# A change to a kernel

A Trainium2 kernel in raw Bass. Each change is traced through the code before it is run; then its result is given, and at the end why.

## The inputs

From the reference program:

~~~python
D_MODEL = 1024
BATCH = 1
SEQ = 256
DEPTH = 1
HEAD_DIM = 64
D_MIX = D_MODEL
N_HEADS_A = (D_MIX // 2) // HEAD_DIM
N_KV_A = 2
N_HEADS_B = (D_MIX // 2) // HEAD_DIM
DILATED_CONFIGS = ((128, 1), (512, 4), (2048, 16))
Q_BLOCK = 128
GRID_W = 64
ROPE_THETA = 10000.0
D_FF = 2816
EPS = 1e-6
NEG_INF = -1e30
A_Q = N_HEADS_A * HEAD_DIM
A_KV = N_KV_A * HEAD_DIM
B_QKV = N_HEADS_B * HEAD_DIM
QKV_COLS = A_Q + 2 * A_KV + 3 * B_QKV
QKV_SPLITS = (A_Q, A_Q + A_KV, A_Q + 2 * A_KV, A_Q + 2 * A_KV + B_QKV, A_Q + 2 * A_KV + 2 * B_QKV)
DEPTH_2 = 2
RG_WIDTH = 512
RG_HEADS = 8
RG_HEAD_DIM = RG_WIDTH // RG_HEADS
RG_CONV = 4
RG_C = 8.0
SB_HEADS = 8
SB_HEAD_DIM = 64
SB_WIDTH = SB_HEADS * SB_HEAD_DIM
SB_QBLOCK = 128
AB_IN = 2 * RG_WIDTH + 3 * SB_WIDTH
AB_MIX = RG_WIDTH + SB_WIDTH
S5_WIDTH = 512
S5_GROUP = 16
S5_GROUPS = S5_WIDTH // S5_GROUP
S5_STATE = 64
MOBA_HEADS = 4
MOBA_HEAD_DIM = 128
MOBA_WIDTH = MOBA_HEADS * MOBA_HEAD_DIM
MOBA_BLOCK = 256
MOBA_TOPK = 3
def setup_inputs(seed=0):
    out = dict(first_inputs(seed))
    for name, value in second_inputs(seed + 1).items():
        if name != "x":
            out[name + "_2"] = value
    return out
def setup_inputs(seed=0):
    import zlib
    import numpy as np
    out = dict(_drawn_inputs(seed))
    spreads = {}
    factors = {'ffn1_post_g': 3.761,
     'mix_post_g': 3.157,
     'q_norm_g': 5.809,
     'k_norm_g': 5.641,
     'ffn2_pre_g': 5.547,
     'ffn2_post_g': 7.597,
     'ab_norm_2': 8.0,
     'ab_conv_b_2': 4.82,
     'ab_gate_a_b_2': 29.134,
     'ab_gate_x_b_2': 24.065,
     'cd_norm_2': 124.736,
     'cd_lam_re_2': 64.0,
     'cd_lam_im_2': 37.76,
     'cd_log_dt_2': 45.064,
     'cd_b_re_2': 53.344,
     'cd_b_im_2': 51.032,
     'cd_c_re_2': 54.144,
     'cd_c_im_2': 52.552,
     'cd_glu_b_2': 200.0,
     'ffn_norm_2': 21.382,
     'final_norm_2': 192.588}
    for name, (base, spread) in spreads.items():
        noise = np.random.default_rng([zlib.crc32(name.encode()), seed]).standard_normal(out[name].shape)
        drawn = base * np.exp(spread * noise) if base else spread * noise
        out[name] = __import__('jax').numpy.asarray(drawn.astype(out[name].dtype))
    for name, factor in factors.items():
        out[name] = (out[name] * factor).astype(out[name].dtype)
    return out
~~~

## The kernel

This version passes the check below. Parts that the changes do not touch are left out, as marked.

~~~python
from contextlib import ExitStack
import math
import numpy as np
import concourse.bass as bass
from concourse import mybir
F32 = mybir.dt.float32
F32R = mybir.dt.float32r
ACT = mybir.ActivationFunctionType
ALU = mybir.AluOpType
AX = mybir.AxisListType
P = 128
SEQ = 256
TT = SEQ // P
D = 1024
KC = D // P
FF = 2816
FCH = FF // P
HD = 64
EPS = 1e-6
NEG = -1e30
GU = 2 * KC * P
# ... lines 22 to 24 left out
S5_T = 4
# ... lines 26 to 37 left out
COL_LAM = COL_BX + 4
COL_DSKIP = COL_LAM + 4
# ... lines 40 to 43 left out
COL_SEL = COL_LDT + S5_TILES
COL_HALFPI = COL_SEL + 2
COL_EPS = COL_HALFPI + 1
N_COLS = COL_EPS + 2
MIX_IN = (9, 10, 8)
MIX_OUT = 4
# ... lines 50 to 55 stand in the diff
STICK_Z = (4, 6, 2, 4)
STICK_R = (6, 2, 4, 2)
STICK_OUT = (6, 7, 4, 5)
STREAM = [("ffn", 0), ("mix", 0), ("ffn", 1), ("mix", 1), ("ffn", 2), ("mix", 2), ("ffn", 3)]
def part_base(kind, n):
    at = 0
    for k, m in STREAM:
        if (k, m) == (kind, n):
            return at
        at += FCH if k == "ffn" else MIX_IN[m] + MIX_OUT
    return at
FFN_ITEM = [part_base("ffn", n) for n in range(4)]
# ... lines 68 to 74 stand in the diff
UNITS = [sum(MIX_IN[:m]) + MIX_OUT * m for m in range(4)]
class Step:
    def __init__(self, sem):
        self.sem, self.count = sem, 0
    def mark(self, instruction):
        self.count += 1
        instruction.then_inc(self.sem, 1)
    def done(self, engine):
        engine.wait_ge(self.sem, self.count)
def build(nc, a):
    with ExitStack() as ctx:
# ... lines 86 to 90 left out
        hT = [sb("hT_" + part, [P, KC, SEQ], F32R) for part in ("high", "low")]
        gu_raw = sb("gu_raw", [P, 2, GU])
        dn_raw = sb("dn_raw", [P, 2, D])
        gu = [sb("gu_" + part, [P, 2, GU], F32R) for part in ("high", "low")]
        dn = [sb("dn_" + part, [P, 2, D], F32R) for part in ("high", "low")]
        act_s = [sb("act_" + part, [P, 2, SEQ], F32R) for part in ("high", "low")]
        ffn_s = sb("ffn_s", [P, 4, SEQ])
        sil_s, prod_s = ffn_s[:, 0:2, :], ffn_s[:, 2:4, :]
        gpost = sb("gpost", [P, 2, D])
        ident = sb("ident", [P, P])
# ... lines 101 to 104 left out
        bb_tail = sb("bb", [P, 2, 4 * P])
        small = sb("small", [P, 352])
        stat = sb("stat", [P, 20, 4])
        TABLES = 11008
        chw = sb("chw", [P, 8, SEQ])[:, :, :]
        scratch = sb("scratch", [P, TABLES + 2 * S5_TILES * SEQ])
        ps = ctx.enter_context(nc.psum_tensor("ps", [P, 8 * 512], F32))
        def bank(i, n=1):
            return ps[:, i * 512:(i + n) * 512]
        at, limit = [0], [TABLES + 2 * S5_TILES * SEQ]
        def take(n):
            at[0] += n
            assert at[0] <= limit[0], at[0]
            return scratch[:, at[0] - n:at[0]]
        postw = scratch[:, 0:2 * D].rearrange("p (t n) -> p t n", t=TT)
        wide = scratch[:, TABLES:TABLES + 2 * S5_TILES * SEQ]
# ... lines 121 to 129 left out
        lag = s5in[:, 1024:1536].rearrange("p (c l m) -> p c l m", c=4, l=S5_T)
        rB = scratch[:, TABLES - 2304:TABLES - 2048]
        squares = scratch[:, 5632:5632 + 2048].rearrange("p (k n) -> p k n", k=4)
        at[0] = 2 * D
# ... lines 134 to 150 left out
        at[0] = 0
        pair_probs = take(2 * 1024).rearrange("p (r n) -> p r n", r=2)
        oT = [d.rearrange("p a (b q) -> p (a b) q", q=SEQ) for d in (dn[0][:, :, :], dn[1][:, :, :])]
        at[0], limit[0] = TABLES - 2048, TABLES
# ... lines 155 to 157 left out
        at[0], limit[0] = 0, TABLES - 2048
# ... lines 159 to 162 left out
        after = at[0]
# ... lines 164 to 166 left out
        igate = take(4 * SEQ).rearrange("p (c s) -> p c s", c=4)
        rga = take(4 * SEQ).rearrange("p (c s) -> p c s", c=4)
        zs = wide[:, 5120:8192].rearrange("p (b h s) -> p b h s", b=4, h=2)
        lg = [s5in[:, 768 * k:768 * (k + 1)].rearrange("p (h s) -> p h s", h=2) for k in range(2)]
# ... lines 171 to 177 stand in the diff
        kM = take(4 * SEQ).rearrange("p (c s) -> p c s", c=4)
        vM = take(TT * 512).rearrange("p (t n) -> p t n", t=TT)
        yT = take(4 * SEQ).rearrange("p (c s) -> p c s", c=4)
        after = at[0]
        s5P1, s5P4, mag_row = (take(1024).rearrange("p (q c) -> p q c", q=4) for _ in range(3))
# ... lines 183 to 192 stand in the diff
        qk = {n: small[:, 16 + 8 * k:24 + 8 * k] for k, n in enumerate(["ss", "var", "std", "rinv"])}
        lam = {n: small[:, 48 + 4 * k:52 + 4 * k]
               for k, n in enumerate(["e", "den", "s", "s2", "acc", "pos", "neg8", "pos8"])}
# ... lines 196 to 198 left out
        def col(k, n=1):
            return cols[:, k:k + n]
        def in_time(v):
            return v.rearrange("p (b s) -> p s b", b=S5_T)
# ... lines 203 to 230 left out
        PASSES = ((0, 0), (0, 1), (1, 0))
        def wait_used(engine, g):
            for f in range(4):
                if FFN_ITEM[f] <= g < FFN_ITEM[f] + FCH:
                    engine.wait_ge(s["up_ready"], FCH * f + g - FFN_ITEM[f] + 1)
            for m in range(3):
                if MIX_ITEM[m] <= g < MIX_ITEM[m] + MIX_IN[m] + MIX_OUT:
                    engine.wait_ge(s["proj_done"], UNITS[m] + g - MIX_ITEM[m] + 1)
        def wait_out(engine, p, t):
            if t == 0:
                engine.wait_ge(s["mix_tt0" if p % 2 else "ffn_tt0"], p // 2 + 1)
            elif p % 2 == 0:
                engine.wait_ge(s["down_done"], FCH * (p // 2 + 1))
            else:
                engine.wait_ge(s["proj_done"], UNITS[p // 2 + 1])
        def wait_unit(engine, m, j):
            if m == 0 and j in ROPE_AT:
                engine.wait_ge(s["raw_ready"], ROPE_AT.index(j) + 1)
            elif m == 0:
                engine.wait_ge(s["proj_free"], 1 if j == 5 else 2)
            elif m == 1:
                if j < 8:
# ... lines 253 to 262 stand in the diff
            if r == 2:
                return kTA.unsqueeze(1)
            dst, u = {0: (qT[0], 0), 1: (qT[0], 1), 3: (qT[1], 0), 4: (qT[1], 1), 5: (kTB, 0),
                      6: (kTB, 1)}[r]
            return dst[:, 2 * u:2 * u + 2, :]
        def pair_stat(p, k):
# ... lines 269 to 282 stand in the diff
            for t in range(TT):
                sp_.dma_start(x[:, t, :], a["x"][:, t, :]).then_inc(s["x_loaded%d" % t], 16)
            sp_.dma_start(gu_raw[:, 0, 0:GU // 2], a["wgu"][0, :, 0:GU // 2]).then_inc(s["first_loaded"], 16)
            sp_.dma_start(gu_raw[:, 0, GU // 2:], a["wgu"][0, :, GU // 2:]).then_inc(s["gu_loaded0"], 16)
            def load_gu(g, slot, guard=True):
                if guard:
                    sp_.wait_ge(s["gu_split"], g - 1)
# ... lines 290 to 322 left out
        def _(pe):
# ... lines 324 to 381 left out
            def ffn(f, n):
# ... lines 383 to 389 left out
                        gate_up(h, (base + h) % 2, r * 2 + (base + h), r * 2 + (G0 + h))
                        down(1 - h, r * 2 + (G0 + h - 1))
# ... lines 392 to 398 stand in the diff
                out = bank(v % banks)
                for h in halves:
                    for k in range(KC):
                        if v == 0 and h == 0:
                            wait_hT(n, k)
                        for pw_, px in PASSES:
                            wk = gu[pw_][:, sl, k * SEQ:(k + 1) * SEQ]
                            cut_ = slice(h * P, (h + 1) * P)
                            lhsT, rhs = ((wk[:, cut_], hT[px][:, k, :]) if feature
                                         else (hT[px][:, k, cut_], wk))
                            i = nc.tensor.matmul(out[:, h * SEQ:(h + 1) * SEQ], lhsT, rhs,
                                                 start=(pw_, px, k) == (0, 0, 0),
                                                 stop=(pw_, px, k) == (1, 0, KC - 1))
                if h == 1:
                    i.then_inc(s["proj_done"], 1)
# ... lines 414 to 435 left out
            def pair_transposes(p):
# ... lines 437 to 445 left out
                i.then_inc(s["pt_psum"], 1)
            def pair_values(p):
                pe.wait_ge(s["pt_ready"], p + 1)
                wait_unit(pe, 0, 0 if p < 4 else 5 if p < 6 else 8)
                if p == PAIRS - 1:
                    pe.wait_ge(s["p_ready"], PAIRS)
                elif p:
                    pe.wait_ge(s["o_ready"], p)
                c = p % 4
                for kt in range(TT):
                    for e in range(2):
                        v = (vA[:, kt, 64 * e:64 * e + 64] if p < PAIRS // 2
                             else vB[:, kt, (2 * c + e) * HD:(2 * c + e + 1) * HD])
                        i = nc.tensor.matmul(pair_bank(p)[64 * e:64 * e + 64, 0:SEQ], v,
# ... lines 460 to 534 stand in the diff
            transposes(1)
            for v in range(3):
                project(0, v, 1, False)
# ... lines 538 to 694 left out
            i.then_inc(s["lag_psum"], 1)
            project(2, 2, 5, True)
            wait_unit(pe, 2, 1)
            pe.wait_ge(s["lag_ready"], 1)
            pe.wait_ge(s["rB_ready"], 5)
            for c in range(4):
                for part in range(2):
                    for b in range(S5_T):
                        for q in range(4):
                            r0 = slice(32 * q, 32 * q + 32)
                            i = nc.tensor.matmul(
                                bank(4 + q)[:, part * SEQ + c * S5_C:part * SEQ + (c + 1) * S5_C],
# ... lines 707 to 724 stand in the diff
                            j = 4 * c + q
                            i = nc.tensor.matmul(
                                out[32 * q:32 * q + 32, b * S5_C + 1:(b + 1) * S5_C],
# ... lines 728 to 744 stand in the diff
        def _(act):
            step = Step(s["act_step"])
            act.dma_start(ident[:, :], a["ident"]).then_inc(s["ident_loaded"], 16)
            act.dma_start(cols[:, :], a["cols"]).then_inc(s["early_loaded"], 16)
            def first_constants():
# ... lines 750 to 753 left out
                for name, dst in (("biasB", biasB[:, :, :]), ("axial", axial[:, :, :, :]),
                                  ("qkg", qkg[:, :, :]), ("rope_b", rope_b[:, :, :, :, :])):
                    act.dma_start(dst, a[name]).then_inc(s["late_loaded"], 16)
            def first_exps():
                act.wait_ge(s["s5c_loaded"], 16)
                step.mark(nc.scalar.activation(lam["e"], col(COL_LAM, 4), ACT.Abs))
                nc.scalar.activation(s5s["dt"], col(COL_LDT, S5_TILES), ACT.Exp).then_inc(s["exp_dt"], 1)
                nc.scalar.activation(s5c[:, 2, :], s5c[:, 2, :], ACT.Exp).then_inc(s["exp_dt"], 1)
                step.done(act)
                nc.scalar.activation(lam["e"], lam["e"], ACT.Exp, scale=-1.0).then_inc(s["lam_e"], 1)
            def gu_high(g):
                if g == 0:
                    act.wait_ge(gu_loaded[0], loaded(0))
                    nc.scalar.activation(gu[0][:, 0, GU // 2:], gu_raw[:, 0, GU // 2:], ACT.Copy) \
                      .then_inc(s["gu_high"], 1)
                    return
                if g >= 2:
                    wait_used(act, g - 2)
                act.wait_ge(gu_loaded[g % 2], loaded(g))
                nc.scalar.activation(gu[0][:, g % 2, :], gu_raw[:, g % 2, :], ACT.Copy) \
                  .then_inc(s["gu_high"], 1)
# ... lines 775 to 805 left out
            def ffn(f, side={}):
                base, G0 = FFN_ITEM[f], FCH * f
                def step_of(i, r=None):
                    plain, arrived = during(i, r)
                    h, static = i % 2, r is None
                    sl = (base + i) % 2
# ... lines 812 to 845 left out
                    first = i + 2
# ... lines 847 to 853 stand in the diff
                for u in range(MIX_OUT - 1):
                    gu_high(MIX_ITEM[m] + MIX_IN[m] + u + 2)
            def post(p):
                c = 1.0 if p % 2 else 4.0
                warm_sqrt()
                for t in range(TT):
                    wait_out(act, p, t)
                    for half in range(2):
# ... lines 862 to 864 left out
                        nc.scalar.activation(squares[:, k, :], bank(k), ACT.Square,
                                             accum_out=st["pss"][:, k:k + 1]).then_inc(s["psq_done"], 1)
                        act.wait_ge(s["psq_done"], 4 * p + k + 1)
                        if half == 0:
                            step.mark(nc.scalar.activation(
                                st["pmean0"][:, t:t + 1], st["pss"][:, k:k + 1], ACT.Identity,
                                scale=c / D, bias=col(COL_EPS + (p % 2 == 0))))
                    step.done(act)
# ... lines 873 to 904 stand in the diff
            act.wait_ge(s["first_loaded"], 16)
            nc.scalar.activation(gu[0][:, 0, 0:GU // 2], gu_raw[:, 0, 0:GU // 2], ACT.Copy) \
# ... lines 907 to 927 left out
            def rope_raw(k):
# ... lines 929 to 933 left out
                src = bank(v % 2).rearrange("p (t n) -> p t n", t=TT)
                if k == 0:
                    act.wait_ge(s["rinv_ready"], 4)
                for t in range(TT):
                    if r == 2:
                        nc.scalar.activation(vA[:, t, :], src[:, t, P:2 * P], ACT.Copy,
                                             scale=st["rinv"][:, t:t + 1])
                    i = nc.scalar.activation(raw[:, k % 2, t * w:(t + 1) * w], src[:, t, 0:w], ACT.Copy,
                                             scale=st["rinv"][:, t:t + 1])
# ... lines 943 to 1130 left out
            for c in range(4):
                act.wait_ge(s["rg_y"], c + 1)
                nc.scalar.activation(oT[0][:, c, :], xc[:, c, :], ACT.Copy).then_inc(s["rg_high"], 1)
# ... lines 1134 to 1146 left out
            act.dma_start(glu, a["glu"]).then_inc(s["cd_loaded"], 16)
            dn_high_first(2)
            ffn(2)
            warm_sqrt()
# ... lines 1151 to 1184 stand in the diff
            norm_out(6)
            gu_high(FFN_ITEM[3] + 1)
# ... lines 1187 to 1192 left out
        def _(dve):
            step = Step(s["dve_step"])
            def gu_low(g):
                if g == 0:
                    dve.wait_ge(s["gu_high"], 1)
                    nc.vector.tensor_tensor(gu[1][:, 0, GU // 2:], gu_raw[:, 0, GU // 2:],
                                            gu[0][:, 0, GU // 2:], ALU.subtract).then_inc(s["gu_split"], 1)
                    return
                dve.wait_ge(s["gu_high"], g + 1)
                nc.vector.tensor_tensor(gu[1][:, g % 2, :], gu_raw[:, g % 2, :], gu[0][:, g % 2, :],
                                        ALU.subtract).then_inc(s["gu_split"], 1)
# ... lines 1204 to 1210 left out
            def low_of(c, src, name, value, done, dst=hT):
                dve.wait_ge(s[name], value)
                nc.vector.tensor_tensor(dst[1][:, c, :], src, dst[0][:, c, :], ALU.subtract) \
                  .then_inc(s[done], 1)
# ... lines 1215 to 1292 left out
            def post_normed(p):
# ... lines 1294 to 1303 left out
                for t in range(TT):
# ... lines 1305 to 1309 left out
                    for half in range(2):
                        hs = halves[half]
                        nc.vector.scalar_tensor_tensor(x[:, t, hs], postw[:, t, hs], rinv, x[:, t, hs],
                                                       ALU.mult, ALU.add).then_inc(s["x_ready"], 1)
            def post_plain(p):
                for t in range(TT):
                    wait_out(dve, p, t)
                    for half in range(2):
# ... lines 1318 to 1358 stand in the diff
                                    gu[0][:, 0, 0:GU // 2], ALU.subtract).then_inc(s["first_low"], 1)
            norm_low(0)
            gu_low(0)
# ... lines 1362 to 1385 left out
            def rope_squares(k):
                w = TT * rope_heads(ROPES[k]) * HD
                src, sq = raw[:, k % 2, 0:w], kTB.rearrange("p c q -> p (c q)")[:, 0:w]
# ... lines 1389 to 1436 left out
                    nc.vector.tensor_scalar(top, top, -HD ** -0.5, None, ALU.mult).then_inc(s["max_ready"], 1)
# ... lines 1438 to 1447 left out
                nc.vector.tensor_scalar(top, top, -1.0, None, ALU.mult).then_inc(s["max_ready"], 1)
# ... lines 1449 to 1516 left out
            post_normed(2)
            norm_low(3)
# ... lines 1519 to 1525 stand in the diff
                gu_low(MIX_ITEM[1] + v + 2)
            def stick_mask(b):
                dve.wait_ge(s["z_psum"], b + 1)
                nc.vector.scalar_tensor_tensor(zs[:, b, :, :], both_banks(STICK_Z[b]), HD ** -0.5,
                                               mask.unsqueeze(1).broadcast_to([P, 2, 384]),
                                               ALU.mult, ALU.add).then_inc(s["z_evac"], 1)
# ... lines 1532 to 1623 left out
            row_scale(4, 7)
            for v in range(2):
# ... lines 1626 to 1632 stand in the diff
            evacuate(2, 2, qM[:, 0:2, :])
            gu_low(MIX_ITEM[2] + 2 + 2)
            def v_of(part):
                return bank(4, 4).rearrange("p (q n) -> p q n", q=4)[:, :, part * SEQ:(part + 1) * SEQ]
            def product(out, in0, in1, op=ALU.mult):
                step.mark(nc.vector.tensor_tensor(out, in0, in1, op))
            def scan(out, src):
# ... lines 1640 to 1690 stand in the diff
            gu_low(FFN_ITEM[3] + 1)
            norm_rows(6)
# ... lines 1693 to 1866 left out
        wide = np.concatenate(blocks, axis=1)
# ... lines 1868 to 1917 left out
    glu = w["cd_glu_w_2"][0].reshape(4, P, 512).transpose(1, 0, 2)
# ... lines 1919 to 1941 left out
    biasM = np.where(diff <= 0, slopes[:, None, None] * diff * P ** 0.5, NEG).astype(f32)
    biasM = biasM.reshape(4, TT, P, SEQ).transpose(2, 0, 1, 3)
# ... lines 1944 to 1964 left out
~~~

## The check

Each version is built for the chip and then run in the instruction-level simulator with its race detector on. The run must end, and the outputs must be finite and agree with the reference within bounds. A version can fail by a data race, a semaphore race, a deadlock, NaN or inf, wrong values, a read of memory that it has not written, or a refusal by the build. The simulator fills memory that was never written with NaN and refuses most reads of bytes that still belong to an earlier tile.

## Change 1, to the kernel above

~~~diff
--- before.py
+++ after.py
@@ -50,6 +50,8 @@
 PAIRS = 8
 ORDER0 = (2, 0, 1, 3, 5, 7, 4, 6, 8, 9, 11, 10, 12)
 ORDER1 = (0, 1, 4, 6, 5, 7, 2, 3, 8, 9, 10, 12, 11, 13)
+ORDER2 = (0, 1, 2, 4, 6, 3, 5, 7, 8, 10, 9, 11)
+HEADS = 4
 ROPES = (2, 0, 1, 3, 5, 4, 6)
 ROPE_AT = (0, 1, 2, 3, 4, 6, 7)
 OUT_ORDER = (0, 2, 1, 3)
@@ -68,7 +70,7 @@
 MIX_ITEM = [part_base("mix", n) for n in range(3)]
 N_ITEMS = FFN_ITEM[3] + FCH
 def stored_at(item):
-    for m, order in enumerate((ORDER0, ORDER1)):
+    for m, order in enumerate((ORDER0, ORDER1, ORDER2)):
         if 0 <= item - MIX_ITEM[m] < len(order):
             return MIX_ITEM[m] + order[item - MIX_ITEM[m]]
     return item
@@ -171,7 +173,10 @@
         lg += [chw[:, 3 * k:3 * k + 3, :].rearrange("p a b -> p (a b)").rearrange("p (h s) -> p h s", h=2)
                for k in range(2)]
         glu = scratch[:, TABLES - 2048:TABLES].rearrange("p (k m) -> p k m", k=4)
-        biasM = chw.rearrange("p (m t) k -> p m t k", m=4)
+        biasM = wide[:, 2048:4096].rearrange("p (m t k) -> p m t k", m=HEADS, t=TT)
+        probs = [wide[:, 4096:4608], wide[:, 4608:5120], bb_tail[:, 0, :], bb_tail[:, 1, :]]
+        in_ffn = ffn_s.rearrange("p a s -> p (a s)")
+        pT = [in_ffn[:, 0:512], in_ffn[:, 512:1024], scratch[:, 8192:8704], in_ffn[:, 0:512]]
         at[0] = 0
         uT = take(4 * SEQ).rearrange("p (c s) -> p c s", c=4)
         qM = take(4 * SEQ).rearrange("p (c s) -> p c s", c=4)
@@ -183,10 +188,6 @@
         s5P2, s5P3 = chw[:, 0:4, :], chw[:, 4:8, :]
         c_raw = chw[:, 0:4, :].rearrange("p (k a) b -> p k (a b)", k=2).rearrange("p k (j m) -> p k j m", j=16)
         b_state = chw[:, 4:8, :].rearrange("p (k a) b -> p k (a b)", k=2).rearrange("p k (c m) -> p k c m", c=4)
-        at[0] = after
-        probs = take(3 * 512).rearrange("p (r n) -> p r n", r=3)
-        pT = take(2 * 512).rearrange("p (r n) -> p r n", r=2)
-        ssc = take(2 * 512).rearrange("p (r n) -> p r n", r=2)
         st = {n: small[:, 160 + 2 * k:162 + 2 * k + 2 * (n in ("ss", "pss"))] for k, n in
               ((0, "ss"), (2, "mean0"), (3, "std"), (4, "rinv"),
                (5, "pss"), (7, "pmean0"), (8, "pstd"), (9, "prinv"), (10, "warm"))}
@@ -253,10 +254,10 @@
                     engine.wait_ge(s["vfree"], j + 1)
                 else:
                     engine.wait_ge(s["proj_free"], j - 5)
-            elif j < 6:
-                engine.wait_ge(s["vfree"], j + 9)
+            elif j in (4, 7):
+                engine.wait_ge(s["proj_free"], 5 if j == 4 else 6)
             else:
-                engine.wait_ge(s["proj_free"], j - 1)
+                engine.wait_ge(s["vfree"], 8 + (j + 1 if j < 4 else j))
         def rope_heads(r):
             return 2 if r == 2 else 4
         def rope_dst(r):
@@ -269,14 +270,8 @@
             return stat[:, 2 * p:2 * p + 2, k:k + 2]
         def pair_bank(p):
             return bank(3 if p < PAIRS - 1 else 4)
-        heads2 = []
-        for m in range(4):
-            a_ = PAIRS + m
-            obank = bank(5 + m % 2)[:, 0:SEQ]
-            heads2.append(dict(a=a_, q=qM[:, m, :], k=kM[:, m, :], v=vM[:, :, m * P:(m + 1) * P],
-                               bias=biasM[:, m, :, :], scale=P ** -0.5, o=obank, heads_out=(obank, 4 + m),
-                               out_free=8 + m - 1 if m >= 2 else None, exp_in=ssc[:, a_ % 2, :], exp_scale=1.0,
-                               probs=probs[:, a_ % 3, :], pT=pT[:, a_ % 2, :]))
+        def head_bank(m):
+            return bank(2 + m % 2)[:, 0:SEQ]
         block = ctx.enter_context(nc.Block())
         @block.sync
         def _(sp_):
@@ -392,7 +387,7 @@
                 down(1, G0 + FCH - 1, stop=True)
             def project(m, v, n, feature, halves=range(2)):
                 item = MIX_ITEM[m] + v
-                sl, banks = item % 2, 4 if m == 2 else 2
+                sl, banks = item % 2, 2
                 pe.wait_ge(s["gu_split"], item + 1)
                 if v >= banks:
                     wait_unit(pe, m, v - banks)
@@ -460,75 +455,49 @@
                                              pair_pT[:, p % 2, 2 * SEQ * e + kt * SEQ:2 * SEQ * e + (kt + 1) * SEQ],
                                              start=kt == 0, stop=kt == TT - 1)
                 i.then_inc(s["v_done"], 1)
-            def out_unit(m, j, t, ks, ready):
+            def out_unit(m, j, t, ks, ready, heads_first=False):
                 u, item = OUT_ORDER[j], MIX_ITEM[m] + MIX_IN[m] + j
                 pe.wait_ge(s["gu_split"], item + 1)
                 out = bank(2 * t + u // 2)[:, (u % 2) * SEQ:(u % 2 + 1) * SEQ]
+                begin, end = (4, 3) if heads_first else (0, KC - 1)
                 for k in ks:
                     pe.wait_ge(*ready(k))
                     for pw_, px in PASSES:
                         i = nc.tensor.matmul(out, oT[px][:, k, t * P:(t + 1) * P],
                                              gu[pw_][:, item % 2, k * SEQ:(k + 1) * SEQ],
-                                             start=(pw_, px, k) == (0, 0, 0),
-                                             stop=(pw_, px, k) == (1, 0, KC - 1))
-                if ks[-1] == KC - 1 and (j, t) == (MIX_OUT - 1, 0):
+                                             start=(pw_, px, k) == (0, 0, begin),
+                                             stop=(pw_, px, k) == (1, 0, end))
+                if ks[-1] == end and (j, t) == (MIX_OUT - 1, 0):
                     i.then_inc(s["mix_tt0"], 1)
-                if ks[-1] == KC - 1 and t == TT - 1:
+                if ks[-1] == end and t == TT - 1:
                     i.then_inc(s["proj_done"], 1)
-            def project_out(m, ready):
-                for u in range(MIX_OUT):
-                    item = MIX_ITEM[m] + MIX_IN[m] + u
-                    pe.wait_ge(s["gu_split"], item + 1)
+            def head_scores(m):
+                wait_unit(pe, 2, 3 if m < 2 else 6)
+                pe.wait_ge(s["s5_mod"], 4)
+                for t in range(TT):
+                    i = nc.tensor.matmul(bank((4, 5, 2, 3)[m])[:, t * SEQ:(t + 1) * SEQ],
+                                         qM[:, m, t * P:(t + 1) * P], kM[:, m, :], start=True, stop=True)
+                i.then_inc(s["s_ready"], 1)
+            def head_transposes(m):
+                pe.wait_ge(s["pn_ready"], PAIRS + m + 1)
+                if m >= 2:
+                    pe.wait_ge(s["pt_ready"], PAIRS + m - 1)
+                for kt in range(TT):
                     for t in range(TT):
-                        out = bank(2 * t + u // 2)[:, (u % 2) * SEQ:(u % 2 + 1) * SEQ]
-                        for k in range(KC):
-                            if u == 0 and t == 0:
-                                name, value = ready(k)
-                                pe.wait_ge(s[name], value)
-                            for pw_, px in PASSES:
-                                i = nc.tensor.matmul(out, hT[px][:, k, t * P:(t + 1) * P],
-                                                     gu[pw_][:, item % 2, k * SEQ:(k + 1) * SEQ],
-                                                     start=(pw_, px, k) == (0, 0, 0),
-                                                     stop=(pw_, px, k) == (1, 0, KC - 1))
-                        if u == MIX_OUT - 1 and t == 0:
-                            i.then_inc(s["mix_tt0"], 1)
-                    i.then_inc(s["proj_done"], 1)
-            def attention(heads):
-                first, last = heads[0]["a"], heads[-1]["a"]
-                for step in range(first, last + 4):
-                    if step <= last:
-                        h = heads[step - first]
-                        if step >= first + 3:
-                            pe.wait_ge(s["p_ready"], step - 2)
-                        for t in range(TT):
-                            i = nc.tensor.matmul(bank(step % 3)[:, t * SEQ:(t + 1) * SEQ],
-                                                 h["q"][:, t * P:(t + 1) * P], h["k"],
-                                                 start=True, stop=True)
-                        i.then_inc(s["s_ready"], 1)
-                    e = step - 2
-                    if first <= e <= last:
-                        pe.wait_ge(s["pn_ready"], e + 1)
-                        if e >= first + 2:
-                            pe.wait_ge(s["pt_ready"], e - 1)
-                        pr = heads[e - first]["probs"]
-                        for kt in range(TT):
-                            for t in range(TT):
-                                o = kt * SEQ + t * P
-                                i = nc.tensor.transpose(bank(3 + e % 2)[:, o:o + P],
-                                                        pr[:, t * SEQ + kt * P:t * SEQ + (kt + 1) * P],
-                                                        ident[:, :])
-                        i.then_inc(s["pt_psum"], 1)
-                    e = step - 3
-                    if first <= e <= last:
-                        h = heads[e - first]
-                        pe.wait_ge(s["pt_ready"], e + 1)
-                        if h["out_free"] is not None:
-                            pe.wait_ge(s["o_ready"], h["out_free"])
-                        for kt in range(TT):
-                            i = nc.tensor.matmul(h["o"], h["v"][:, kt, :],
-                                                 h["pT"][:, kt * SEQ:(kt + 1) * SEQ],
-                                                 start=kt == 0, stop=kt == TT - 1)
-                        i.then_inc(s["v_done"], 1)
+                        o = kt * SEQ + t * P
+                        i = nc.tensor.transpose(bank(4 + m % 2)[:, o:o + P],
+                                                probs[m][:, t * SEQ + kt * P:t * SEQ + (kt + 1) * P], ident[:, :])
+                i.then_inc(s["pt_psum"], 1)
+            def head_values(m):
+                pe.wait_ge(s["pt_ready"], PAIRS + m + 1)
+                pe.wait_ge(s["max_ready"], PAIRS + 3 + m % 2)
+                wait_unit(pe, 2, 4 if m < 2 else 7)
+                if m >= 2:
+                    pe.wait_ge(s["o_ready"], PAIRS + m - 1)
+                for kt in range(TT):
+                    i = nc.tensor.matmul(head_bank(m), vM[:, kt, m * P:(m + 1) * P],
+                                         pT[m][:, kt * SEQ:(kt + 1) * SEQ], start=kt == 0, stop=kt == TT - 1)
+                i.then_inc(s["v_done"], 1)
             pe.wait_ge(s["ident_loaded"], 16)
             transposes(0)
             ffn(0, 0)
@@ -707,18 +676,14 @@
                                 bb(S5_T - 1 - b, part)[r0, c, :], uT[r0, c, b * S5_C:(b + 1) * S5_C],
                                 start=b == 0, stop=b == S5_T - 1)
             i.then_inc(s["bu_done"], 1)
-            for v in range(3, 8):
-                project(2, v, 5, v < 6)
-            pe.wait_ge(s["s5_mod"], 4)
-            for c in range(4):
+            def s5_out(c):
                 out = bank(6 + c // 2)[:, c % 2 * SEQ:(c % 2 + 1) * SEQ]
                 for l in range(S5_T):
                     for q in range(4):
                         r0 = slice(32 * q, 32 * q + 32)
                         nc.tensor.matmul(out[r0, l * S5_C:SEQ], lag[r0, c, l, :], uT[r0, c, 0:SEQ - l * S5_C],
                                          start=l == 0, stop=False)
-                if c == 0:
-                    pe.wait_ge(s["s5_dem"], 2)
+                pe.wait_ge(s["s5_dem"], 2)
                 for b in range(S5_T):
                     for part, X in ((0, s5P4), (1, s5P1)):
                         for q in range(4):
@@ -728,17 +693,53 @@
                                 cc(part, j // 8)[:, j % 8, b, :], X[:, q, c * S5_C:(c + 1) * S5_C - 1],
                                 start=False, stop=(b, part) == (S5_T - 1, 1))
                 i.then_inc(s["y_done"], 1)
+            def glu_out():
+                pe.wait_ge(s["y_sum"], 4)
+                for o in range(4):
+                    for k in range(4):
+                        if o == 0:
+                            pe.wait_ge(s["y_gelu"], k + 1)
+                        i = nc.tensor.matmul(bank(6 + o // 2)[:, o % 2 * SEQ:(o % 2 + 1) * SEQ],
+                                             glu[:, k, o * P:(o + 1) * P], yT[:, k, :], start=k == 0, stop=k == 3)
+                    if o % 2:
+                        i.then_inc(s["glu_psum"], 1)
+            def mixed2(k):
+                return (s["s5_done"], k + 1) if k < 4 else (s["o_ready"], PAIRS + k - 3)
+            project(2, 3, 5, True)
+            project(2, 4, 5, False)
+            project(2, 5, 5, True)
+            project(2, 6, 5, True)
+            project(2, 7, 5, False, (0,))
+            head_scores(0)
+            head_scores(1)
+            project(2, 7, 5, False, (1,))
+            head_scores(2)
+            head_scores(3)
+            s5_out(0)
+            s5_out(1)
+            head_transposes(0)
+            head_transposes(1)
+            s5_out(2)
+            s5_out(3)
+            head_values(0)
+            head_transposes(2)
+            head_values(1)
+            head_transposes(3)
+            glu_out()
+            head_values(2)
+            head_values(3)
             wait_unit(pe, 2, 7)
-            for o in range(4):
-                for k in range(4):
-                    if o == 0:
-                        pe.wait_ge(s["y_gelu"], k + 1)
-                    i = nc.tensor.matmul(bank(4 + o)[:, 0:SEQ], glu[:, k, o * P:(o + 1) * P], yT[:, k, :],
-                                         start=k == 0, stop=k == 3)
-                i.then_inc(s["glu_psum"], 1)
-            pe.wait_ge(s["s5_done"], 4)
-            attention(heads2)
-            project_out(2, lambda k: ("s5_done", k + 1) if k < 4 else ("o_ready", 8 + k - 3))
+            own, heads = range(4), range(4, KC)
+            out_unit(2, 0, 0, heads, mixed2, True)
+            out_unit(2, 0, 1, heads, mixed2, True)
+            out_unit(2, 1, 0, heads, mixed2, True)
+            for t in range(TT):
+                out_unit(2, 0, t, own, mixed2, True)
+            out_unit(2, 1, 0, own, mixed2, True)
+            out_unit(2, 1, 1, [*heads, *own], mixed2, True)
+            for j in range(2, MIX_OUT):
+                for t in range(TT):
+                    out_unit(2, j, t, [*heads, *own], mixed2, True)
             transposes(6)
             ffn(3, 6)
         @block.scalar
@@ -847,7 +848,7 @@
             def evacuate(m, v, dst):
                 act.wait_ge(s["proj_done"], UNITS[m] + v + 1)
                 for t in range(TT):
-                    i = nc.scalar.activation(dst[:, t, :], bank(v % (4 if m == 2 else 2))[:, t * SEQ:(t + 1) * SEQ], ACT.Copy,
+                    i = nc.scalar.activation(dst[:, t, :], bank(v % 2)[:, t * SEQ:(t + 1) * SEQ], ACT.Copy,
                                              scale=st["rinv"][:, t:t + 1])
                 i.then_inc(s["proj_free"], 1)
             def out_splits(m):
@@ -873,32 +874,21 @@
                     nc.scalar.activation(st["pstd"][:, t:t + 1], st["pss"][:, k:k + 1], ACT.Sqrt,
                                          scale=c / D, bias=st["pmean0"][:, t:t + 1]) \
                       .then_inc(s["pstd_ready"], 1)
-            def attention(heads):
-                first, last = heads[0]["a"], heads[-1]["a"]
-                for e in range(first, last + 4):
-                    if e <= last:
-                        h = heads[e - first]
-                        act.wait_ge(s["max_ready"], e + 1)
-                        if e >= first + 3:
-                            act.wait_ge(s["pt_psum"], e - 2)
-                        for t in range(TT):
-                            i = nc.scalar.activation(
-                                h["probs"][:, t * SEQ:(t + 1) * SEQ], h["exp_in"][:, t * SEQ:(t + 1) * SEQ],
-                                ACT.Exp, bias=stat[:, h["a"], t:t + 1], scale=h["exp_scale"],
-                                accum_out=stat[:, h["a"], 2 + t:3 + t])
-                        i.then_inc(s["p_ready"], 1)
-                    g = e - 2
-                    if first <= g <= last:
-                        h = heads[g - first]
-                        act.wait_ge(s["pt_psum"], g + 1)
-                        if g >= first + 2:
-                            act.wait_ge(s["v_done"], g - 1)
-                        nc.scalar.activation(h["pT"], bank(3 + g % 2), ACT.Copy).then_inc(s["pt_ready"], 1)
-                    g = e - 3
-                    if first <= g <= last and heads[g - first]["heads_out"] is not None:
-                        act.wait_ge(s["v_done"], g + 1)
-                        src, c = heads[g - first]["heads_out"]
-                        nc.scalar.activation(hT[0][:, c, :], src, ACT.Copy).then_inc(s["o_high"], 1)
+            def head_exps(m):
+                act.wait_ge(s["max_ready"], PAIRS + m + 1)
+                for t in range(TT):
+                    to = probs[m][:, t * SEQ:(t + 1) * SEQ]
+                    i = nc.scalar.activation(to, to, ACT.Exp, bias=stat[:, m, t:t + 1], scale=1.0,
+                                             accum_out=stat[:, m, 2 + t:3 + t])
+                i.then_inc(s["p_ready"], 1)
+            def head_pT_out(m):
+                act.wait_ge(s["pt_psum"], PAIRS + m + 1)
+                if m == 3:
+                    act.wait_ge(s["v_done"], PAIRS + 1)
+                nc.scalar.activation(pT[m], bank(4 + m % 2), ACT.Copy).then_inc(s["pt_ready"], 1)
+            def head_high(m):
+                act.wait_ge(s["v_done"], PAIRS + m + 1)
+                nc.scalar.activation(oT[0][:, 4 + m, :], head_bank(m), ACT.Copy).then_inc(s["o_high"], 1)
             act.wait_ge(s["early_loaded"], 16)
             step.mark(nc.scalar.activation(st["warm"][:, 0:1], col(COL_HALFPI), ACT.Copy))
             step.done(act)
@@ -1151,34 +1141,53 @@
             norm(5, (0,))
             norm_out(5)
             norm(5, (1,))
-            for v in range(8):
-                if v < 6:
-                    gu_high(MIX_ITEM[2] + v + 2)
-                else:
-                    gu_high(MIX_ITEM[2] + v + 2)
-                    evacuate(2, v, vM[:, :, (v % 2) * SEQ:(v % 2 + 1) * SEQ])
-                if v == 0:
-                    act.wait_ge(s["cc_ready"], 1)
-                    act.wait_ge(s["bT_psum"], 1)
-                    nc.scalar.activation(chw[:, 4:8, :], bank(4, 2), ACT.Copy).then_inc(s["bT_ready"], 1)
-                if v == 1:
-                    act.wait_ge(s["lag_psum"], 1)
-                    nc.scalar.activation(lag.rearrange("p c l m -> p (c l m)"), bank(6), ACT.Copy) \
-                      .then_inc(s["lag_ready"], 1)
-            act.wait_ge(s["s5_dem"], 2)
+            def next_high2(v):
+                gu_high(MIX_ITEM[2] + v + 2)
+            next_high2(0)
+            act.wait_ge(s["cc_ready"], 1)
+            act.wait_ge(s["bT_psum"], 1)
+            nc.scalar.activation(chw[:, 4:8, :], bank(4, 2), ACT.Copy).then_inc(s["bT_ready"], 1)
+            next_high2(1)
+            act.wait_ge(s["lag_psum"], 1)
+            nc.scalar.activation(lag.rearrange("p c l m -> p (c l m)"), bank(6), ACT.Copy).then_inc(s["lag_ready"], 1)
+            next_high2(2)
+            act.wait_ge(s["bu_done"], 1)
             act.dma_start(biasM, a["biasM"]).then_inc(s["biasM_loaded"], 16)
-            for c in range(4):
+            next_high2(3)
+            evacuate(2, 4, vM[:, :, 0:SEQ])
+            for v in range(4, 7):
+                next_high2(v)
+            step.mark(nc.scalar.activation(st["warm"][:, 0:1], col(COL_HALFPI), ACT.Exp))
+            step.done(act)
+            head_exps(0)
+            head_exps(1)
+            evacuate(2, 7, vM[:, :, SEQ:2 * SEQ])
+            head_exps(2)
+            head_exps(3)
+            def s5_gelu(c):
                 act.wait_ge(s["y_sum"], c + 1)
                 nc.scalar.activation(yT[:, c, :], yT[:, c, :], ACT.Gelu_apprx_tanh).then_inc(s["y_gelu"], 1)
+            for c in range(2):
+                s5_gelu(c)
+            for m in range(2):
+                head_pT_out(m)
+            next_high2(7)
+            for c in range(2, 4):
+                s5_gelu(c)
+            head_pT_out(2)
+            head_high(0)
+            head_pT_out(3)
+            head_high(1)
             for c in range(4):
-                act.wait_ge(s["glu_psum"], c + 1)
-                nc.scalar.activation(uT[:, c, :], bank(4 + c)[:, 0:SEQ], ACT.Sigmoid,
+                act.wait_ge(s["glu_psum"], c // 2 + 1)
+                nc.scalar.activation(uT[:, c, :], bank(6 + c // 2)[:, c % 2 * SEQ:(c % 2 + 1) * SEQ], ACT.Sigmoid,
                                      bias=col(COL_GLUB + c)).then_inc(s["glu_sig"], 1)
+            head_high(2)
+            head_high(3)
             for c in range(4):
                 act.wait_ge(s["s5_y"], c + 1)
-                nc.scalar.activation(hT[0][:, c, :].rearrange("p (s b) -> p s b", b=S5_T), in_time(yT[:, c, :]),
+                nc.scalar.activation(oT[0][:, c, :].rearrange("p (s b) -> p s b", b=S5_T), in_time(yT[:, c, :]),
                                      ACT.Copy).then_inc(s["s5_high"], 1)
-            attention(heads2)
             out_splits(2)
             warm_sqrt()
             norm(6, (0,))
@@ -1318,41 +1327,25 @@
                         hs = slice(half * 512, (half + 1) * 512)
                         nc.vector.tensor_tensor(x[:, t, hs], x[:, t, hs], bank(2 * t + half), ALU.add) \
                           .then_inc(s["x_ready"], 1)
-            def attention(heads):
-                first, last = heads[0]["a"], heads[-1]["a"]
-                for e in range(first, last + 4):
-                    if e == first:
-                        dve.wait_ge(s["biasM_loaded"], 16)
-                    if e <= last:
-                        h = heads[e - first]
-                        n_ = h["a"]
-                        scores = bank(e % 3)
-                        dve.wait_ge(s["s_ready"], e + 1)
-                        if e >= first + 2:
-                            dve.wait_ge(s["p_ready"], e - 1)
-                        for t in range(TT):
-                            step.mark(nc.vector.tensor_tensor_reduce(
-                                out=h["exp_in"][:, t * SEQ:(t + 1) * SEQ],
-                                in0=scores[:, t * SEQ:(t + 1) * SEQ], in1=h["bias"][:, t, :],
-                                scale=h["scale"], scalar=-3e38, op0=ALU.add, op1=ALU.max,
-                                accum_out=stat[:, n_, t:t + 1]))
-                        step.done(dve)
-                        nc.vector.tensor_scalar(stat[:, n_, 0:2], stat[:, n_, 0:2], -1.0, None,
-                                                ALU.mult).then_inc(s["max_ready"], 1)
-                    g = e - 1
-                    if first <= g <= last:
-                        h = heads[g - first]
-                        dve.wait_ge(s["p_ready"], g + 1)
-                        step.mark(nc.vector.reciprocal(stat[:, h["a"], 2:4], stat[:, h["a"], 2:4]))
-                        step.done(dve)
-                        for t in range(TT):
-                            pr = h["probs"][:, t * SEQ:(t + 1) * SEQ]
-                            i = nc.vector.tensor_scalar(pr, pr, stat[:, h["a"], 2 + t:3 + t], None, ALU.mult)
-                        i.then_inc(s["pn_ready"], 1)
-                    g = e - 3
-                    if first <= g <= last and heads[g - first]["heads_out"] is not None:
-                        src, c = heads[g - first]["heads_out"]
-                        low_of(c, src, "o_high", 8 + c - 3, "o_ready")
+            def head_max(m):
+                dve.wait_ge(s["biasM_loaded"], 16)
+                dve.wait_ge(s["s_ready"], PAIRS + m + 1)
+                for t in range(TT):
+                    step.mark(nc.vector.tensor_tensor_reduce(
+                        out=probs[m][:, t * SEQ:(t + 1) * SEQ],
+                        in0=bank((4, 5, 2, 3)[m])[:, t * SEQ:(t + 1) * SEQ], in1=biasM[:, m, t, :],
+                        scale=P ** -0.5, scalar=-3e38, op0=ALU.add, op1=ALU.max, accum_out=stat[:, m, t:t + 1]))
+                step.done(dve)
+                nc.vector.tensor_scalar(stat[:, m, 0:2], stat[:, m, 0:2], -1.0, None, ALU.mult) \
+                  .then_inc(s["max_ready"], 1)
+            def head_normal(m):
+                dve.wait_ge(s["p_ready"], PAIRS + m + 1)
+                step.mark(nc.vector.reciprocal(stat[:, m, 2:4], stat[:, m, 2:4]))
+                step.done(dve)
+                for t in range(TT):
+                    pr = probs[m][:, t * SEQ:(t + 1) * SEQ]
+                    i = nc.vector.tensor_scalar(pr, pr, stat[:, m, 2 + t:3 + t], None, ALU.mult)
+                i.then_inc(s["pn_ready"], 1)
             dve.wait_ge(s["early_loaded"], 16)
             dve.wait_ge(s["first_high"], 1)
             nc.vector.tensor_tensor(gu[1][:, 0, 0:GU // 2], gu_raw[:, 0, 0:GU // 2],
@@ -1519,7 +1512,7 @@
             norm_rows(3)
             def evacuate(m, v, dst):
                 dve.wait_ge(s["proj_done"], UNITS[m] + v + 1)
-                nc.vector.tensor_tensor(dst, bank(v % (4 if m == 2 else 2)).rearrange("p (h s) -> p h s", h=2),
+                nc.vector.tensor_tensor(dst, bank(v % 2).rearrange("p (h s) -> p h s", h=2),
                                         rB[:, :].unsqueeze(1).broadcast_to([P, 2, SEQ]), ALU.mult) \
                   .then_inc(s["vfree"], 1)
             def next_low(v):
@@ -1626,7 +1619,7 @@
                 dve.wait_ge(s["proj_done"], UNITS[2] + v + 1)
                 for h in range(2):
                     i = nc.vector.tensor_tensor(in_time(uT[:, 2 * v + h, :]),
-                                                bank(v % 4)[:, h * SEQ:(h + 1) * SEQ].rearrange("p (s b) -> p s b", b=S5_T),
+                                                bank(v)[:, h * SEQ:(h + 1) * SEQ].rearrange("p (s b) -> p s b", b=S5_T),
                                                 rB.rearrange("p (s b) -> p s b", b=S5_T), ALU.mult)
                 i.then_inc(s["vfree"], 1)
                 gu_low(MIX_ITEM[2] + v + 2)
@@ -1640,51 +1633,66 @@
                 step.mark(nc.vector.tensor_tensor_scan(
                     out.rearrange("p q c -> p (q c)"), mag_row.rearrange("p q c -> p (q c)"),
                     src.rearrange("p q c -> p (q c)"), 0.0, ALU.mult, ALU.add))
+            def next_low2(v):
+                gu_low(MIX_ITEM[2] + v + 2)
+            def s5_sum(c):
+                nc.vector.scalar_tensor_tensor(yT[:, c, :], uT[:, c, :], col(COL_DSKIP + c),
+                                               bank(6, 2)[:, c * SEQ:(c + 1) * SEQ], ALU.mult, ALU.add) \
+                  .then_inc(s["y_sum"], 1)
             dve.wait_ge(s["trig"], 2)
             dve.wait_ge(s["cc_ready"], 1)
             dve.wait_ge(s["bu_done"], 1)
             for out, part, tab in ((s5P3, 1, tabC), (s5P4, 0, tabS), (s5P1, 0, tabC), (s5P2, 1, tabS)):
                 nc.vector.tensor_tensor(out, v_of(part), tab, ALU.mult).then_inc(s["s5_mod"], 1)
-            evacuate(2, 3, qM[:, 2:4, :])
-            gu_low(MIX_ITEM[2] + 3 + 2)
             dve.wait_ge(s["s5_mod"], 4)
             product(s5P1, s5P1, s5P2, ALU.add)
+            evacuate(2, 3, kM[:, 0:2, :])
+            next_low2(3)
             step.done(dve)
             scan(s5P2, s5P1)
-            evacuate(2, 4, kM[:, 0:2, :])
-            gu_low(MIX_ITEM[2] + 4 + 2)
             dve.wait_ge(s["s5_sub"], 1)
             step.done(dve)
             scan(s5P1, s5P3)
+            next_low2(4)
             product(s5P4, s5P2, tabC)
             step.done(dve)
             product(s5P3, s5P1, tabS)
             step.done(dve)
             nc.vector.tensor_tensor(s5P4, s5P4, s5P3, ALU.subtract).then_inc(s["s5_dem"], 1)
-            evacuate(2, 5, kM[:, 2:4, :])
-            gu_low(MIX_ITEM[2] + 5 + 2)
+            evacuate(2, 5, qM[:, 2:4, :])
+            next_low2(5)
             product(s5P1, s5P1, tabC)
             product(s5P2, s5P2, tabS)
             step.done(dve)
             nc.vector.tensor_tensor(s5P1, s5P1, s5P2, ALU.add).then_inc(s["s5_dem"], 1)
-            for v in (6, 7):
-                gu_low(MIX_ITEM[2] + v + 2)
+            evacuate(2, 6, kM[:, 2:4, :])
+            for m in range(HEADS):
+                head_max(m)
+            head_normal(0)
+            head_normal(1)
+            dve.wait_ge(s["y_done"], 2)
+            for c in range(2):
+                s5_sum(c)
+            head_normal(2)
+            head_normal(3)
+            next_low2(6)
             dve.wait_ge(s["y_done"], 4)
-            for c in range(4):
-                nc.vector.scalar_tensor_tensor(yT[:, c, :], uT[:, c, :], col(COL_DSKIP + c),
-                                               bank(6, 2)[:, c * SEQ:(c + 1) * SEQ], ALU.mult, ALU.add) \
-                  .then_inc(s["y_sum"], 1)
-            dve.wait_ge(s["glu_psum"], 4)
+            for c in range(2, 4):
+                s5_sum(c)
+            for m in range(2):
+                low_of(4 + m, head_bank(m), "o_high", PAIRS + m + 1, "o_ready", oT)
+            next_low2(7)
             for c in range(4):
                 dve.wait_ge(s["glu_sig"], c + 1)
                 nc.vector.tensor_tensor(yT[:, c, :], yT[:, c, :], uT[:, c, :], ALU.mult) \
                   .then_inc(s["s5_y"], 1)
+            for m in range(2, HEADS):
+                low_of(4 + m, head_bank(m), "o_high", PAIRS + m + 1, "o_ready", oT)
             for c in range(4):
                 dve.wait_ge(s["s5_high"], c + 1)
-                nc.vector.tensor_tensor(hT[1][:, c, :].rearrange("p (s b) -> p s b", b=S5_T), in_time(yT[:, c, :]),
-                                        hT[0][:, c, :].rearrange("p (s b) -> p s b", b=S5_T), ALU.subtract) \
+                nc.vector.tensor_tensor(oT[1][:, c, :].rearrange("p (s b) -> p s b", b=S5_T), in_time(yT[:, c, :]),
+                                        oT[0][:, c, :].rearrange("p (s b) -> p s b", b=S5_T), ALU.subtract) \
                   .then_inc(s["s5_done"], 1)
-            attention(heads2)
             out_splits(2)
             post_plain(5)
             norm_low(6)
~~~

### Trace

1. Hunks in order.
   - `ORDER2`, `HEADS`, and `stored_at` extended to mix 2.
   - `biasM` moves from `chw` to `wide[:, 2048:4096]`. `probs` goes to `wide` and `bb_tail`, `pT` to `ffn_s` and `scratch[:, 8192:8704]`. The `probs`/`pT`/`ssc` takes are removed.
   - `wait_unit` for m=2 is renumbered over `vfree` and `proj_free`. `head_bank` is banks 2 and 3.
   - `project` uses two banks for every mix.
   - PE: `attention` and `project_out` are replaced by `head_scores`, `head_transposes`, `head_values`, `s5_out`, `glu_out` and `out_unit(..., True)`.
   - ACT: `head_exps`, `head_pT_out`, `head_high`, the gelu and sigmoid loops, and `oT` in place of `hT`.
   - DVE: `head_max`, `head_normal`, `s5_sum`, the product into `yT`, lows into `oT`. The line `dve.wait_ge(s["glu_psum"], 4)` is removed.

2. Weights order. Positions 3..7 now hold stored units 4, 6, 3, 5, 7, that is k-low, v-low, q-high, k-high, v-high. PE calls `project` with True, False, True, True, False. DVE evacuates 3 to `kM[:, 0:2]`, 5 to `qM[:, 2:4]`, 6 to `kM[:, 2:4]`, and ACT evacuates 4 and 7 to `vM`. These agree. Positions 8..11 hold 8, 10, 9, 11, matching `OUT_ORDER` (0, 2, 1, 3).

3. `wait_unit` counts. DVE increments `vfree` for v = 0, 1, 2, 3, 5, 6, making 9..14. The formula gives j=0: 9, j=3: 12, j=5: 13, j=6: 14. ACT gives `proj_free` 5 for v=4 and 6 for v=7, as the first branch asks. `project(2, 7)` uses bank 1 and waits for unit 5, `vfree` 13, in both halves; only h==1 increments `proj_done`.

4. Scores and PSUM reuse. Could scores land on banks that DVE still reads through `v_of`? `head_scores` waits `s5_mod` 4, which covers all four reads of banks 4..7, so the later `s5_out` on banks 6 and 7 is covered in PE order as well. Heads 2 and 3 score into banks 2 and 3. `head_values(0)` reuses bank 2 after `max_ready` 11, the third head's maximum. `head_values(2)` waits `o_ready` 9, after both the ACT and DVE reads of bank 2.

5. Transposes and `pT`. `head_transposes(0)` writes bank 4 after `pn_ready` 9, which follows `head_max(0)`. Head 2 reuses bank 4 after `pt_ready` 9. `pT[3]` shares bytes with `pT[0]`; `act.wait_ge(s["v_done"], PAIRS + 1)` for m == 3 orders the overwrite after `head_values(0)`.

6. Do the queues block each other? ACT runs exps 0 and 1, evacuate 7, exps 2 and 3. PE issues scores 0 and 1, the second half of 7, scores 2 and 3. DVE evacuates 6 before any `head_max`. For gu item M+9, `next_high2(7)` needs `proj_done` for unit 7 and a load that waits `gu_split` M+8, which `next_low2(5)` supplies. PE's `glu_out` waits `y_sum` 4 and `y_gelu` 4, which depend on `y_done` 4, already issued. `head_values(2)` waits `o_ready` 9; DVE produces it before its own `glu_sig` loop. No cycle appears in the printed lines.

7. `s5_sum`. DVE reads bank 6 after `y_done` 2 while PE may write bank 7 for c = 2, 3. Distinct banks. The GLU matmul into bank 6 then waits `y_sum` 4.

8. GLU, with the removed wait. PE runs `glu_out`: for o in 0..3, for k in 0..3, a matmul reads `yT[:, k, :]`; `if o % 2: i.then_inc(s["glu_psum"], 1)`. So `glu_psum` is 1 after o=1 and 2 after o=3. ACT: `act.wait_ge(s["glu_psum"], c // 2 + 1)`, so c=0 needs only 1; it writes `uT[:, 0, :]` and brings `glu_sig` to 1. DVE: `dve.wait_ge(s["glu_sig"], c + 1)` and then writes `yT[:, c, :]` in place. At c=0 that write needs only that o=0 and o=1 have finished. The matmuls of o=2 and o=3 still have `yT[:, 0, :]` as their moving operand.

9. Does anything else order DVE's write after o=3? Before the loop DVE waits `y_done` 4 (PE before `glu_out`), `o_high` 9 and 10 (from `v_done` 9 and 10, `head_values(0)` and `(1)`, both issued before `glu_out`), and `gu_high` for M+9 (from `proj_done` of unit 7). None reaches past o=1. In the other direction, PE waits `y_gelu` only at o == 0 and nothing between o=1 and o=2. ACT's sigmoids precede `head_high(2)`, so no later PE event slips in. The Trainium skill says engines are independent processors synchronised only by semaphores. The old line `dve.wait_ge(s["glu_psum"], 4)` was this guard. For c=0 and c=1 the write is unordered with eight matmuls' reads; for c=2 `glu_sig` 3 implies `glu_psum` 2, which closes it.

10. Could it be harmless by timing? PE has eight fp32 matmuls of 256 columns after `glu_psum` 1, while ACT and DVE need one sigmoid and one product before the first write. Overlap is plausible, and a race detector needs no overlap once no chain exists.

11. `uT` is overwritten by the sigmoid: its readers, the `bu_done` matmuls, `s5_out` and `s5_sum`, all precede `glu_psum` 1 through `y_sum` 4. Closed.

12. Output units. Early groups occupy banks 0, 2 and 1, with start at k=4 and stop at k=3, never two open groups in one bank. Bank 2 is written after `o_ready` 12. `proj_done` is counted once per unit, on t=1's closing chunk.

13. New space. `uT` through `vM` and `yT` take 5120 words and three more tables reach 8192; `pT[2]` ends at 8704, exactly where `rB` begins. What else lives in `wide[:, 2048:5120]` and when `dn` is next split stand in left-out lines and are not judged.

14. Weighing: counts, banks and queue order hold where printed. The one open path is `yT[:, 0:2, :]`, written by DVE on `glu_sig` 1 and 2 while PE's o=2 and o=3 matmuls may still read it. It exists on every schedule as an unordered pair, so the race detector is expected to report it before any comparison of values.

Verdict before the run: it fails with a data race (chance of passing: 5 in 100).

### Result

The version failed with a data race.

~~~text
RaceCondition: Single-core race (core 0)
WRITE(scratch) without proper synchronization with prior op READ(scratch) which is PE instruction #6397, but this WRITE is only synchronized with PE instructions through #6392.
Prior Instruction I-4038 :  PE Matmult out=[dt.float32@ps_set+3840:[[4096, 128], [1, 256]]] in=[dt.float32@scratch_set+4096:[[19200, 128], [1, 256]], dt.float32@scratch_set+9344:[[19200, 128], [1, 128]]] start_tensor_calc=True stop_tensor_calc=False tile_size=(128, 128) tile_position=(0, 0) 
Current Instruction I-6765 : DVE TensorTensor wait:S[glu_sig]>=1 out=[dt.float32@scratch_set+4096:[[19200, 128], [1, 256]]] in=[dt.float32@scratch_set+4096:[[19200, 128], [1, 256]], dt.float32@scratch_set:[[19200, 128], [1, 256]]] op=AluOpType.mult  update:S[s5_y]++1
  Fi
~~~

## Trying a fix

Steps 8 and 9 found this. PE #6397 is o=3, k=0 (`ps_set+3840`, glu at 9344) reading `yT[:, 0, :]` at 4096; #6392 is o=1, k=3, all that `glu_sig` 1 implies. DVE must wait for `glu_psum` 2, now its final count.

~~~diff
--- before.py
+++ after.py
@@ -1683,4 +1683,5 @@
                 low_of(4 + m, head_bank(m), "o_high", PAIRS + m + 1, "o_ready", oT)
             next_low2(7)
+            dve.wait_ge(s["glu_psum"], 2)
             for c in range(4):
                 dve.wait_ge(s["glu_sig"], c + 1)
~~~

The increment to 2 sits on o=3, k=3, the last reader of `yT`, so both early products are now ordered after all sixteen matmuls. The old count 4 would never arrive. `glu_out` needs `y_sum` and `y_gelu`, which are issued before this wait, so no cycle forms. The remaining risk is a later fault in the output units or in left-out lines that reuse `dn`, which the first race could have hidden. Chance of passing: 88 in 100.

The patched version passed the check.

The run confirms that the one restored wait was the only repair the check needed; the patched version was not run on a chip. It cures the fault and keeps the rest of the change. It gives up overlap of the first two products with the matmuls of `o` = 2 and `o` = 3. The forecast's "the last reader of `yT`" holds for PE alone: ACT and DVE read `yT` again for `s5_high` and `s5_done`. No printed line needs the same mend.

## Why change 1 failed

The rule is in the Trainium skill's architecture overview: engines run independently unless a semaphore joins them, so a write over bytes that another engine read earlier needs waits, direct or through a chain, that cover each of those reads. Before the change, `dve.wait_ge(s["glu_psum"], 4)`, against four increments, protected `yT`. A chip could multiply gated values in place of `yT`; that was not run.

The trace in hindsight. Steps 8 and 9 decided it.

Step 9 is false in "For c=0 and c=1 the write is unordered with eight matmuls' reads": `yT[:, c, :]` is read only at `k` = c, so each write conflicts with two matmuls, `o` = 2 and `o` = 3, four in all. Step 10 is false in "one sigmoid and one product before the first write": the product is that write, so only the sigmoid precedes it.

Step 13 left the contents of `wide[:, 2048:5120]` and the `dn` splits to left-out lines. The patched version, one wait away, passed, which settles that doubt for the simulator. No second fault showed.

To carry over. When a change drops a consumer's wait on a semaphore's final count, check every later write over what the signalling loop reads: an earlier count may release it while later iterations of that loop still read the operand.
